# A change to a kernel

A Trainium2 kernel in raw Bass. Each change is traced through the code before it is run; then its result is given, and at the end why.

## The inputs

From the reference program:

~~~python
D_MODEL = 1024
BATCH = 1
SEQ = 256
DEPTH = 2
CTX_LEN = 256
GRID_W = 64
EPS = 1e-6
N_MOD = 9
D_FF = 2816
FNET_GROUPS = 4
FNET_GROUP_DIM = 128
FNET_DIM = FNET_GROUPS * FNET_GROUP_DIM
NA_HEADS = 8
NA_HEAD_DIM = 64
NA_DIM = NA_HEADS * NA_HEAD_DIM
NA_KH = 8
NA_KW = 16
AB_IN_DIM = FNET_DIM + 3 * NA_DIM
AB_OUT_DIM = FNET_DIM + NA_DIM
MLA_HEADS = 8
MLA_NOPE = 128
MLA_ROPE = 64
MLA_V = 128
MLA_Q_RANK = 384
MLA_KV_RANK = 128
MLA_IN_DIM = MLA_Q_RANK + MLA_KV_RANK + MLA_ROPE
ROPE_BASE = 10000.0
Q_BLOCK = 128
N_EVEN = (DEPTH + 1) // 2
N_ODD = DEPTH // 2
DEPTH_2 = 1
ATTN_GROUPS = ((128, 1), (512, 4), (2048, 16))
N_ATTN_GROUPS = 3
HEADS_PER_GROUP = 8
HEAD_DIM_A = 64
ATTN_GROUP_WIDTH = HEADS_PER_GROUP * HEAD_DIM_A
ATTN_QKV_WIDTH = N_ATTN_GROUPS * ATTN_GROUP_WIDTH
DN_HEADS = 8
DN_HEAD_DIM = 128
DN_WIDTH = DN_HEADS * DN_HEAD_DIM
CONV_WIDTH = 4
CHUNK = 64
N_EXPERT_GROUPS = 4
EXPERTS_PER_GROUP = 4
N_EXPERTS = N_EXPERT_GROUPS * EXPERTS_PER_GROUP
def setup_inputs(seed=0):
    out = dict(first_inputs(seed))
    for name, value in second_inputs(seed + 1).items():
        if name != "x":
            out[name + "_2"] = value
    return out
def setup_inputs(seed=0):
    import zlib
    import numpy as np
    out = dict(_drawn_inputs(seed))
    spreads = {}
    factors = {'norm_g': 3.672,
     'ab_rpb': 8.0,
     'mla_g_q': 8.0,
     'mla_g_kv': 8.0,
     'q_norm_2': 5.176,
     'k_norm_2': 8.0,
     'dn_out_norm_2': 2.88,
     'b_router_group_2': 5.364,
     'b_router_expert_2': 8.0,
     'norm_ple_2': 18.278}
    for name, (base, spread) in spreads.items():
        noise = np.random.default_rng([zlib.crc32(name.encode()), seed]).standard_normal(out[name].shape)
        drawn = base * np.exp(spread * noise) if base else spread * noise
        out[name] = __import__('jax').numpy.asarray(drawn.astype(out[name].dtype))
    for name, factor in factors.items():
        out[name] = (out[name] * factor).astype(out[name].dtype)
    return out
~~~

## The kernel

This version passes the check below. Parts that the changes do not touch are left out, as marked.

~~~python
from contextlib import ExitStack, contextmanager
import numpy as np
import concourse.bass as bass
from concourse import mybir
F32 = mybir.dt.float32
F32R = mybir.dt.float32r
ALU = mybir.AluOpType
ACT = mybir.ActivationFunctionType
AX = mybir.AxisListType
P = 128
D = 1024
KT = D // P
SEQ = 256
TOK = 2 * SEQ
QT = SEQ // P
N_MOD = 9
FF_TILES = 2816 // P
N_EXPERTS = 16
EXP_TILES = N_EXPERTS * 2
EPS = 1e-6
NEG = -1e30
# ... lines 22 to 34 stand in the diff
    ("up2", 44, UNIT, (11, 11, 11, 11)), ("down2", 24, UNIT, (2, 2, 2, 2)),
    ("mla_in", 5, UNIT, (2, 1, 1, 1)), ("mla_uq", 6, 6 * P, (3, 3, 3, 3)),
# ... lines 37 to 47 left out
SIZES = {name: n for name, _, n, _ in STREAM}
FIRST, COUNT, READS = {}, {}, {}
_u, _r = 0, (1, 1, 1, 1)
for _name, _n, _, _g in STREAM:
    FIRST[_name], COUNT[_name], READS[_name] = _u, _n, _r
# ... lines 53 to 64 stand in the diff
    ("norm_ple", KT), ("a_log", 8), ("dt_bias", 8), ("b_router", 20),
# ... lines 66 to 72 left out
    def __init__(self, sem, start=0):
        self.sem, self.base, self.k = sem, start, 0
# ... lines 75 to 85 left out
        for (t, per), s in zip(tallies, starts):
            t.base, t.k = i * per + s, 0
        yield i
        for t, per in tallies:
            assert t.k == per, (t.k, per)
    for (t, per), s in zip(tallies, starts):
        t.base, t.k = s + n * per, 0
# ... lines 93 to 95 left out
    half = (i[:, None] // 64 == i[None, :] // 64).astype(float)
    base = np.concatenate([eye, np.ones((P, P)), half], 1)
# ... lines 98 to 117 left out
    add = [np.where(o, 0.0, NEG) for o in ok]
    by_residue = n.reshape(P, 2).T.reshape(-1)
    add = [a[by_residue][:, by_residue] for a in add]
# ... lines 121 to 124 left out
    up = np.where(i[None, :] >= i[:, None], 0.0, NEG)
# ... lines 126 to 140 left out
def chunk_maker(inputs):
# ... lines 142 to 155 left out
        n, _, kt, _ = a.shape
        per = -(-kt // 8)
# ... lines 158 to 162 left out
    def pack(w, per):
        a = fm(w)
        n, _, kt, _ = a.shape
# ... lines 166 to 175 stand in the diff
    uq = f["mla_w_uq"][0].reshape(384, 8, 192)
    uq = np.concatenate([uq[:, :, :128].reshape(384, 1024), uq[:, :, 128:].reshape(384, 512)], 1)
# ... lines 178 to 184 stand in the diff
        "mla_o": units(f["mla_w_o"][0]),
        "b_qk": units(w_in[:, :3072]), "b_v": moving(w_in[:, 3072:4608]), "b_conv": units(w_in[:, 4608:7680]),
# ... lines 187 to 191 left out
    }
# ... lines 193 to 202 stand in the diff
    feat = lambda a: a.T.reshape(-1, P, a.shape[0]).transpose(1, 0, 2)
    rows = lambda v: np.broadcast_to(v.reshape(1, -1), (P, v.size))
    cond = np.stack([cols(f["c"][0]), cols(f["c_ctx"])], 2).reshape(P, -1)
# ... lines 206 to 228 left out
def build_program(nc, dram, out, last_phase="ple"):
    ctx = ExitStack()
    phases = PHASES[:PHASES.index(last_phase) + 1]
    with ctx:
        def sb(name, shape, dt=F32):
            return ctx.enter_context(nc.sbuf_tensor(name, shape, dt))
# ... lines 235 to 241 stand in the diff
        A = FF_TILES * TOK
# ... lines 243 to 247 left out
        base = sb("base", [P, 3 * P])
# ... lines 249 to 254 left out
        mods = sb("mods", [P, 2 * N_MOD * KT, 2])
        gains = sb("gains", [P, 6, KT, 2])
        cond = sb("cond", [P, KT, 2])
# ... lines 258 to 274 left out
        h_hi, h_lo = (view(h_all[:, j * H:(j + 1) * H], (KT, TOK)) for j in range(2))
# ... lines 276 to 279 left out
        def P_(name):
            a, b = PCOL[name]
            return par[:, a:b]
        lin = ctx.enter_context(nc.psum_tensor("lin", [P, 4, 512], F32))
# ... lines 284 to 289 stand in the diff
        inner_ready = sem("inner_ready")
        vec, act_own = sem("vector_step"), sem("scalar_step")
        made = {}
        def S(name):
            if name not in made:
                made[name] = sem(name)
            return made[name]
        A_U, A_Q, A_K, A_V = (j * 2048 for j in range(4))
        A_DFT, A_BIAS, A_FV, A_P, A_PT, A_OSB = 8192, 9472, 13568, 14592, 16128, 17664
        M_CQ, M_CKV, M_KR, M_QR = 0, 768, 1280, 1792
        M_CQH, M_CQL, M_CKH, M_CKL = 2816, 3584, 4352, 4864
        M_KRR, M_QRR, M_QN, M_KN, M_V, M_P, M_PT, M_ROPE, M_OSB = (
            5376, 5888, 6912, 8960, 13056, 17152, 18688, 20224, 20864)
        B_QK, B_V, B_BANDS, B_SC, B_P, B_PT, B_OSB = 0, 6144, 9216, 10240, 11776, 13312, 14848
        OA_HI, OA_LO = 20480, 21504
# ... lines 305 to 388 left out
        NORMS = {
            "ffn0": (0, TOK, "load"), "mixer_a": (1, TOK, "down0"), "ffn1": (2, TOK, "ab_out"),
            "ffn2": (3, TOK, "down1"), "mla": (4, TOK, "down2"), "ffn3": (5, SEQ, "mla_o"),
            "attn_b": (6, SEQ, "down3"), "moe": (7, SEQ, "b_out"), "ple": (8, SEQ, "exp_down"),
        }
        NORM_AFTER = {src: ph for ph, (_, _, src) in NORMS.items()}
# ... lines 395 to 410 left out
        def norm_shift(n, k, s):
# ... lines 412 to 421 stand in the diff
            view(small[:, 32:48], (2, 8)), view(small[:, 48:64], (2, 8)), view(small[:, 64:80], (2, 8)),
# ... lines 423 to 430 left out
        new_v, state, mixed = W(D_A, 16, P), W(D_T, 8, P), W(D_T + 1024, 8, P)
# ... lines 432 to 440 left out
        def scalar_delta(act, group_norm):
            def conv_high(i, j):
                u0 = FIRST["b_conv"] + j
                slot, u = u0 % SLOTS, i * 4 + u0
                act.wait_ge(raw_loaded[slot], (i + u0 // SLOTS + 1) * 16)
                act.wait_ge(units_done, u - SLOTS + 1)
                act.activation(whi[slot][:, :], raw[slot][:, :], ACT.Copy).then_inc(S("conv_high"), 1)
            def conv_first(i, j):
                w = view(P_("conv_w"), (24, 4))
                w = w[:, 4 * i + j] if isinstance(i, int) else wide(w[:, bass.ds(i * 4 + j, 1)])
                act.wait_ge(units_done, i * 4 + FIRST["b_conv"] + j + 1)
                if not isinstance(i, int) or 4 * i + j >= 2:
                    act.wait_ge(S("conv_done"), i * 4 + j - 1)
                act.activation(gbuf[j % 2][:, 0:SEQ], lin[:, j, 0:SEQ], ACT.Copy, scale=w[:, 3:4]).then_inc(S("conv_first"), 1)
# ... lines 455 to 631 left out
        def vector_moe(dve, own, link):
# ... lines 633 to 668 left out
            for tt in range(2):
                ins = dve.tensor_tensor(combine[:, tt].rearrange("p (g e) -> p g e", g=4),
                                        r_hot[:, tt].unsqueeze(2).broadcast_to([P, 4, 4]),
                                        r_w[:, tt].unsqueeze(1).broadcast_to([P, 4, 4]), ALU.mult)
# ... lines 673 to 712 stand in the diff
            else:
# ... lines 714 to 725 stand in the diff
            "moe": ["exp_up", "exp_down"], "ple": ["ple_gate", "ple_w"],
        }
        @block.sync
        def _(sp):
# ... lines 730 to 736 stand in the diff
        def _(pool):
            for ph in phases:
                if ph == "mixer_a":
                    pool.wait_ge(lin_read[3], READS["down0 end"][3])
                    pool.dma_start(W(A_DFT, 1280), dram["c_dft"]).then_inc(S("dft_in"), 16)
                    pool.dma_start(W(A_BIAS, 4096), dram["bias"].rearrange("p a b c -> p (a b c)")).then_inc(S("bias_in"), 16)
# ... lines 743 to 757 left out
        def _(act):
# ... lines 759 to 762 left out
            def done_here(ins):
                act.wait_ge(act_own, own.inc(ins))
            def norm_root(ph):
                n, cols, src = NORMS[ph]
                for k in range(KT if src == "load" else KT - 1):
                    if src == "load":
# ... lines 769 to 774 stand in the diff
                        ins = act.activation(dst[:, k, 0:cols], x[:, k, 0:cols], ACT.Square, scale=scale)
                    ins.then_inc(S("sq_ready"), 1)
                act.activation(small[:, 16:17], ones[:, 0:1], ACT.Sqrt)
                act.wait_ge(S("mean_ready"), n + 1)
                act.activation(rstd, inv_mean, ACT.Sqrt).then_inc(S("rstd_ready"), 1)
            def norm_high(ph):
                n, cols, _ = NORMS[ph]
# ... lines 782 to 800 left out
                        one(0, j)
# ... lines 802 to 824 stand in the diff
                items = group_norms(kind)
# ... lines 826 to 877 left out
            def high_part(groups, g, g0):
                _, (dv, hi, _) = groups[g]
                act.wait_ge(S("ot_full"), g0 + g + 1)
                act.activation(hi, out_tiles(dv), ACT.Copy).then_inc(S("ot_hi"), 1)
# ... lines 882 to 896 stand in the diff
                    for n in range(12):
                        act.wait_ge(units_done, FIRST["ab_uqk"] + n + 1)
                        act.activation(W(A_U, 12, TOK)[:, n], lin[:, n % 4], ACT.Copy,
                                       scale=NA_SCALE if n // 4 == 1 else 1.0).then_inc(lin_read[n % 4], 1)
                    for b in range(4):
                        act.wait_ge(units_done, FIRST["ab_v"] + 4)
# ... lines 903 to 957 left out
        def _(dve):
            own = Tally(vec)
            item, group = [0], [0]
# ... lines 961 to 976 stand in the diff
                    link(dve.tensor_copy(whi[s][:, 0:n], r[:, 0:n]))
                dve.tensor_tensor(wlo[s][:, 0:n], r[:, 0:n], whi[s][:, 0:n].bitcast(F32), ALU.subtract)\
                    .then_inc(weights_split, 1)
            def begin(stage):
                for j in range(LOOK):
                    split(stage, 0, j)
# ... lines 983 to 990 left out
            def through(stage, turn=None):
                bs, n = body(stage), COUNT[stage]
                whole, rest = divmod(n, bs)
                def one(i, j, last):
                    if last:
                        split_ahead(stage, i * bs + j)
                    else:
# ... lines 998 to 1005 stand in the diff
                else:
                    loops = 0
# ... lines 1008 to 1028 left out
            def norm(ph):
                n, cols, _ = NORMS[ph]
                if n:
                    norm_mean(ph)
                dve.wait_ge(S("rstd_rows"), n + 1)
                for t in range(KT + 1):
                    if t < KT:
                        for s in range(cols // SEQ):
                            c = slice(s * SEQ, (s + 1) * SEQ)
                            rows = rstd_rows[:, c]
                            if ph == "attn_b":
                                link(dve.scalar_tensor_tensor(x[:, t, c], x[:, t, c], P_("final_g")[:, t:t + 1], rows,
                                                              ALU.mult, ALU.mult))
                                rows = rstd_rows[:, SEQ:TOK]
                            ins = dve.scalar_tensor_tensor(W(0, KT, TOK)[:, t, c], x[:, t, c], norm_gain(ph, t, s), rows,
                                                           ALU.mult, ALU.mult)
                        ins.then_inc(S("h_scaled"), 1)
                    if t >= 1:
                        k = t - 1
                        dve.wait_ge(S("h_hi_ready"), 8 * n + k + 1)
                        for s in range(cols // SEQ):
                            c = slice(s * SEQ, (s + 1) * SEQ)
# ... lines 1051 to 1058 stand in the diff
                ins.then_inc(S("squares_added"), 1)
            def last_square(stage, cols):
                d = KT - 1
                for sq, gain in squares_for(NORM_AFTER[stage]):
# ... lines 1063 to 1065 left out
                        xs = sq[:, d, 0:cols]
                    ins = dve.tensor_tensor(sq[:, d, 0:cols], xs, xs, ALU.mult)
# ... lines 1068 to 1076 stand in the diff
                    row = combine_rows[:, bass.ds(i, 1), :].rearrange("p a t -> p (a t)") if not isinstance(i, int) \
                        else combine_rows[:, i]
                    link(dve.tensor_tensor(g, g, row, ALU.mult))
                dve.tensor_tensor(g, g, lin[:, j, 0:cols], ALU.mult).then_inc(lin_read[j], 1)
                dve.wait_ge(lin_read[j], i + READS[stage][j] + 1)
                hi, lo = (e_hi, e_lo) if experts else (a_hi, a_lo)
                at = lambda v: (v[:, t, 0:cols] if isinstance(t, int)
                                else v[:, bass.ds(t, 1), 0:cols].rearrange("p a t -> p (a t)"))
                link(dve.tensor_copy(at(hi), g))
                dve.tensor_tensor(at(lo), g, at(hi).bitcast(F32), ALU.subtract).then_inc(inner_ready, 1)
            def ffn_up(stage, cols):
                def ffn_turn(i, j):
                    if j % 2:
                        inner(stage, cols, i, j)
# ... lines 1091 to 1093 left out
            def add_to_x(stage, j_unit, d, scale_of, cols):
# ... lines 1095 to 1102 stand in the diff
                    xs = x[:, d, t]
# ... lines 1104 to 1169 left out
            def low_part(groups, g, g0):
                _, (dv, hi, lo) = groups[g]
                dve.wait_ge(S("ot_hi"), g0 + g + 1)
                dve.tensor_tensor(lo, out_tiles(dv), hi.bitcast(F32), ALU.subtract).then_inc(S("ot_done"), 1)
            dve.memset(zero[:, :], 0.0)
            link(dve.memset(eps[:, :], EPS))
            for b in range(4):
# ... lines 1177 to 1237 stand in the diff
                    norm(ph)
                    through("ab_uqk")
                    through("ab_v")
                    for b in range(4):
                        dve.wait_ge(lin_read[b], READS["ab_v end"][b])
# ... lines 1243 to 1301 left out
                if ph == "ple":
# ... lines 1303 to 1310 left out
                    for n in range(8):
                        dve.wait_ge(units_done, FIRST["ple_w"] + n // 4 + 1)
                        t = W(8192, 8, SEQ)[:, n]
                        dve.tensor_tensor(t, lin[:, n % 4, 0:SEQ], t, ALU.mult).then_inc(lin_read[n % 4], 1)
# ... lines 1315 to 1318 left out
        @block.tensor
# ... lines 1320 to 1329 stand in the diff
            def stationary(out_, slot, cols, hi, lo, start, stop, norm_of=None):
                for n, c in enumerate(cols):
                    if norm_of:
                        pe.wait_ge(S("h_ready"), 8 * NORMS[norm_of][0] + n + 1)
                    a, b = whi[slot][:, c * P:(c + 1) * P], wlo[slot][:, c * P:(c + 1) * P]
                    pe.matmul(out_, a, hi[n], start=start and n == 0, stop=False)
                    pe.matmul(out_, a, lo[n], start=False, stop=False)
                    ins = pe.matmul(out_, b, hi[n], start=False, stop=stop and n == len(cols) - 1)
                return ins
# ... lines 1339 to 1343 left out
            def norm(ph):
                n, cols, src = NORMS[ph]
                nt = cols // P
                squares = squares_for(ph)
                def add_up(k, start, stop):
                    for q, (sq, _) in enumerate(squares):
                        for c in range(nt):
                            ins = pe.matmul(sum_cols[:, q * nt + c:q * nt + c + 1], sq[:, k, c * P:(c + 1) * P], ones[:, 0:1],
                                            start=start and q == c == 0,
# ... lines 1353 to 1363 stand in the diff
                ins.then_inc(S("sums_done"), 1)
                pe.wait_ge(S("rstd_ready"), n + 1)
                for c in range(nt * len(squares)):
                    ins = pe.matmul(rstd_rows[:, c * P:(c + 1) * P], rstd[:, c:c + 1].to_broadcast([P, P]), ident,
                                    start=True, stop=True)
                ins.then_inc(S("rstd_rows"), 1)
# ... lines 1370 to 1387 left out
            def panels(stage, cols, norm_of=None, beside=None, between=None):
                hi, lo = tiles(h_hi, cols), tiles(h_lo, cols)
                def one(i, j):
# ... lines 1391 to 1406 stand in the diff
                else:
                    for i in range(first, n):
                        for j in range(4):
# ... lines 1410 to 1428 stand in the diff
                    pe.wait_ge(S("mods_copied"), n)
# ... lines 1430 to 1468 stand in the diff
                    g = group[0]
# ... lines 1470 to 1557 left out
                return ins
# ... lines 1559 to 1577 stand in the diff
                if ph == "mixer_a":
                    panels("ab_uqk", TOK, ph)
                    for j in range(4):
                        slot = ready("ab_v", 0, j)
# ... lines 1582 to 1811 left out
    dram = {n: nc.dram_tensor(n, a.shape, mybir.dt.from_np(a.dtype), kind="ExternalInput").ap() for n, a in arrays.items()}
# ... lines 1813 to 1817 left out
~~~

## The check

Each version is built for the chip and then run in the instruction-level simulator with its race detector on. The run must end, and the outputs must be finite and agree with the reference within bounds. A version can fail by a data race, a semaphore race, a deadlock, NaN or inf, wrong values, a read of memory that it has not written, or a refusal by the build. The simulator fills memory that was never written with NaN and refuses most reads of bytes that still belong to an earlier tile.

## Change 1, to the kernel above

~~~diff
--- before.py
+++ after.py
@@ -22,13 +22,11 @@
 UNIT = 8 * P
 SLOTS = 4
 LOOK = 3
-MIX_LOOK = 2
 FIRST_GROUP = 3
 NA_SCALE = 64 ** -0.5
 MLA_SCALE = 192 ** -0.5
 STREAM = [
-    ("ada", 24, UNIT, (0, 0, 0, 0)), ("mix", 160, UNIT, (10, 10, 10, 10)),
-    ("up0", 4, UNIT, (1, 1, 1, 1)), ("down0", 24, UNIT, (2, 2, 2, 2)),
+    ("up0", 44, UNIT, (11, 11, 11, 11)), ("down0", 24, UNIT, (2, 2, 2, 2)),
     ("ab_uqk", 12, UNIT, (3, 3, 3, 3)), ("ab_v", 4, UNIT, (1, 1, 1, 1)),
     ("ab_out", 8, UNIT, (2, 2, 2, 2)),
     ("up1", 44, UNIT, (11, 11, 11, 11)), ("down1", 24, UNIT, (2, 2, 2, 2)),
@@ -53,12 +51,51 @@
     _u, _r = _u + _n, tuple(a + b for a, b in zip(_r, _g))
     READS[_name + " end"] = _r
 NEXT_STAGE = {a[0]: b[0] for a, b in zip(STREAM, STREAM[1:])}
-N_ADA = 2 * 9 * D // 1536
-ADA_UNITS = 12
-ADA_FIRST = COUNT["ada"] // ADA_UNITS
-MIX_TURNS = COUNT["mix"] // 16
-SPLIT0 = N_ADA * ADA_UNITS
-assert ADA_FIRST + MIX_TURNS == N_ADA and ADA_FIRST * 1536 == 3 * D
+def body(stage):
+    return 12 if stage.startswith("down") else 16 if stage == "exp_down" else 4
+N_ADA = 2 * 9 * D // 2048
+PAIRS = 8 * N_ADA
+REGIONS = (("up0", "down0"), ("up1", "down1"))
+REGION_PAIRS = (PAIRS - 8) // len(REGIONS)
+POSITION = {name: (r, COUNT[region[0]] if name == region[1] else 0) for r, region in enumerate(REGIONS) for name in region}
+def pair_after(stage, j):
+    if stage not in POSITION:
+        return None
+    r, at = POSITION[stage]
+    m, odd = divmod(at + j - 2, 2)
+    return None if odd or not 0 <= m < REGION_PAIRS else 8 + r * REGION_PAIRS + m
+def group_after(stage, j):
+    p = pair_after(stage, j) if j >= 0 else None
+    return p // 8 if p is not None and p % 8 == 7 else None
+def load_order():
+    order = [("pair", p) for p in range(8)]
+    for name, n, _, _ in STREAM:
+        r, at = POSITION.get(name, (None, 0))
+        for j in range(n):
+            q = at + j
+            if r is not None and q >= 6 and q % 2 == 0:
+                order.append(("pair", 8 + r * REGION_PAIRS + (q - 6) // 2))
+            order.append((name, j))
+        if r is not None and at:
+            order.append(("pair", 8 + (r + 1) * REGION_PAIRS - 1))
+    return order
+def load_plan():
+    holder, loads, plan = [None] * SLOTS, [0] * SLOTS, {}
+    for name, j in load_order():
+        if name == "pair":
+            b = j % 2 if j < 8 else 1
+            slots = (2 * b, 2 * b + 1)
+        else:
+            slots = ((POSITION[name][1] + j) % 2 if name in POSITION else (FIRST[name] + j) % SLOTS,)
+        waits = sorted({holder[q] for q in slots if holder[q]})
+        for q in slots:
+            holder[q] = (name, j)
+        if name != "pair":
+            loads[slots[0]] += 1
+        plan[name, j] = (slots[0], loads[slots[0]], waits)
+    return plan
+PLAN = load_plan()
+PAIR_LOADS = {p: sum(1 for o in range(p + 1) if (o % 2 if o < 8 else 1) == (p % 2 if p < 8 else 1)) for p in range(PAIRS)}
 PARAMS = [
     ("cond", KT * 2), ("ada_b", 2 * N_MOD * KT), ("norm_g", 6 * KT), ("final_g", KT), ("g_q", 3), ("g_kv", 1),
     ("norm_mix", KT), ("q_norm", 1), ("k_norm", 1), ("conv_w", 24 * 4), ("dn_norm", 1), ("norm_ffn", KT),
@@ -166,10 +203,9 @@
         a = a.reshape(n // per, per, P, kt, P).transpose(0, 2, 1, 3, 4)
         return np.ascontiguousarray(a).reshape(n // per, P, per * kt * P)
     def by_group(w):
-        a = w.reshape(2, KT, P, -1).transpose(1, 2, 0, 3).reshape(KT, P, N_ADA, 3, 512)
-        return a.transpose(2, 0, 3, 1, 4).reshape(-1, 2, P, 512).transpose(0, 2, 1, 3).reshape(-1, P, UNIT)
+        a = w.reshape(2, KT, P, -1).transpose(1, 2, 0, 3).reshape(KT, P, N_ADA, 2048)
+        return np.ascontiguousarray(a.transpose(2, 0, 1, 3)).reshape(PAIRS, P, 2048)
     f = inputs
-    ada = by_group(f["ada_w"])
     w_in = f["w_in_2"][0]
     ab, ml = f["ab_w_in"][0], f["mla_w_in"][0]
     rope_w = ml[:, 512:]
@@ -178,7 +214,6 @@
     eg = f["w_expert_gate_2"][0].reshape(16, D, 256).transpose(1, 0, 2).reshape(D, 4096)
     eu = f["w_expert_up_2"][0].reshape(16, D, 256).transpose(1, 0, 2).reshape(D, 4096)
     out = {
-        "ada": ada[:COUNT["ada"]],
         "ab_uqk": units(ab[:, :1536]), "ab_v": moving(ab[:, 1536:]), "ab_out": units(f["ab_w_out"][0]),
         "mla_in": units(np.concatenate([ml, rope_w], 1)),
         "mla_uq": pack(uq, 2), "mla_uk": pack(f["mla_w_uk"][0], 4), "mla_uv": moving(f["mla_w_uv"][0], 512, 1),
@@ -193,10 +228,9 @@
     for n in range(4):
         out[f"up{n}"] = up(f["ffn_w_gate"][n // 2, n % 2], f["ffn_w_up"][n // 2, n % 2])
         out[f"down{n}"] = down(f["ffn_w_down"][n // 2, n % 2])
-    mixed = out["up0"][:4 * MIX_TURNS].reshape(4 * MIX_TURNS, 1, P, UNIT)
-    out["mix"] = np.concatenate([mixed, ada[COUNT["ada"]:].reshape(4 * MIX_TURNS, 3, P, UNIT)], 1)
-    out["up0"] = out["up0"][4 * MIX_TURNS:]
-    return {k: v.reshape(COUNT[k], P, SIZES[k]) for k, v in out.items()}
+    out = {k: v.reshape(COUNT[k], P, SIZES[k]) for k, v in out.items()}
+    out["ada"] = by_group(f["ada_w"])
+    return out
 def host_inputs(inputs):
     f = {k: np.asarray(v) for k, v in inputs.items()}
     cols = lambda v: v.reshape(-1, P).T
@@ -235,7 +269,8 @@
         def sem(name):
             return ctx.enter_context(nc.semaphore(name))
         x = sb("x", [P, KT, TOK])
-        raw = [sb(f"raw{s}", [P, UNIT]) for s in range(SLOTS)]
+        raw_all = sb("raw_all", [P, SLOTS * UNIT])
+        raw = [raw_all[:, s * UNIT:(s + 1) * UNIT] for s in range(SLOTS)]
         whi = [sb(f"whi{s}", [P, UNIT], F32R) for s in range(SLOTS)]
         wlo = [sb(f"wlo{s}", [P, UNIT], F32R) for s in range(SLOTS)]
         H = KT * TOK
@@ -284,6 +319,8 @@
         pair = [ctx.enter_context(nc.psum_tensor(f"pair{j}", [P, 2, 512], F32)) for j in range(2)]
         norm_bank = pair[1][:, 1]
         raw_loaded = [sem(f"raw_loaded{s}") for s in range(SLOTS)]
+        pair_loaded = [sem(f"pair_loaded{b}") for b in range(2)]
+        pairs_done = sem("pairs_done")
         weights_split = sem("weights_split")
         units_done = sem("units_done")
         lin_read = [sem(f"lin_read{b}") for b in range(4)]
@@ -412,10 +449,6 @@
             return mod(n // 3, (0, 3, 6)[n % 3], k, s) if n < 6 else zero[:, :]
         def mod(layer, m, k, s):
             return mods[:, layer * 72 + m * 8 + k, s:s + 1]
-        def body(stage):
-            return 12 if stage.startswith("down") else 16 if stage in ("exp_down", "mix") else 4
-        def step(stage):
-            return 4 if stage == "mix" else 1
         def width(stage, j):
             return 6 * P if stage.startswith("down") and j % 3 == 2 else SIZES[stage]
         beta, alpha, minus_abs, soft, decay_rate, gate = (
@@ -673,40 +706,37 @@
             ins.then_inc(S("combine_ready"), 1)
             dve.wait_ge(S("comb_read"), 8)
         block = ctx.enter_context(nc.Block())
+        def unit_waits(sp, stage, j):
+            for name, n in PLAN[stage, j][2]:
+                if name == "pair":
+                    sp.wait_ge(pairs_done, n + 1)
+                else:
+                    sp.wait_ge(weights_split, FIRST[name] + n + 1)
+        def load_pair(sp, p):
+            b = p % 2 if p < 8 else 1
+            unit_waits(sp, "pair", p)
+            sp.dma_start(raw_all[:, 2 * b * UNIT:2 * (b + 1) * UNIT], dram["w_ada"][p]).then_inc(pair_loaded[b], 16)
         def load_unit(sp, stage, i, j):
-            bs = body(stage)
-            u0 = FIRST[stage] + j
             n = width(stage, j)
-            u = i * bs + u0
-            first = isinstance(i, int) and i == 0
-            if stage == "ada" and first:
-                pass
-            elif stage == "ada" or (stage == "mix" and (j % 4 or (first and j == 0))) or (stage == "up0" and j % 4):
-                sp.wait_ge(units_done, u - SLOTS + 1)
-            elif stage == "mix":
-                sp.wait_ge(weights_split, i * 4 + j // 4)
-            elif stage == "up0":
-                sp.wait_ge(weights_split, 4 * MIX_TURNS)
+            slot = PLAN[stage, j][0]
+            if isinstance(i, int):
+                u = i * body(stage) + j
+                slot = PLAN[stage, u][0]
+                unit_waits(sp, stage, u)
+                src = dram["w_" + stage][u][:, 0:n]
             else:
-                sp.wait_ge(weights_split, u - SLOTS + 1 - SPLIT0)
-            src = dram["w_" + stage][bass.ds(i * bs + j, 1)].rearrange("a p n -> p (a n)")[:, 0:n]
-            sp.dma_start(raw[u0 % SLOTS][:, 0:n], src).then_inc(raw_loaded[u0 % SLOTS], 16)
+                sp.wait_ge(weights_split, i * body(stage) + (FIRST[stage] + j - SLOTS + 1))
+                src = dram["w_" + stage][bass.ds(i * body(stage) + j, 1)].rearrange("a p n -> p (a n)")[:, 0:n]
+            sp.dma_start(raw[slot][:, 0:n], src).then_inc(raw_loaded[slot], 16)
         def load_stage(sp, stage):
             bs = body(stage)
             whole, rest = divmod(COUNT[stage], bs)
-            first = 0
-            if stage == "mix":
-                load_unit(sp, stage, 0, 0)
-                turn = lambda i, n: [load_unit(sp, stage, i, j if j % 4 else j + 4) for j in range(16) if j < 12 or j % 4 or n]
-                turn(0, 1)
-                with sp.Fori(1, MIX_TURNS - 1) as i:
-                    turn(i, 1)
-                return turn(MIX_TURNS - 1, 0)
-            if stage == "ada":
-                for j in range(bs):
-                    load_unit(sp, stage, 0, j)
-                first = 1
+            first = 1
+            for j in range(min(bs, COUNT[stage])):
+                load_unit(sp, stage, 0, j)
             if whole - first >= 2:
+                for u in range(bs, whole * bs):
+                    assert PLAN[stage, u][2] == [(stage, u - SLOTS)] and PLAN[stage, u][0] == PLAN[stage, u % bs][0]
                 with sp.Fori(first, whole) as i:
                     for j in range(bs):
                         load_unit(sp, stage, i, j)
@@ -714,12 +744,17 @@
                 for i in range(first, whole):
                     for j in range(bs):
                         load_unit(sp, stage, i, j)
-            for j in range(rest):
+            for j in range(rest if whole else 0):
                 load_unit(sp, stage, whole, j)
-        TILE0 = {"up0": 2 * MIX_TURNS}
-        INNER = {"mix": 0, "up0": 2 * MIX_TURNS, "up1": FF_TILES, "up2": 2 * FF_TILES, "up3": 3 * FF_TILES, "exp_up": 4 * FF_TILES}
+        def load_region(sp, r):
+            for name, j in load_order():
+                if name == "pair" and 0 <= j - 8 - r * REGION_PAIRS < REGION_PAIRS:
+                    load_pair(sp, j)
+                elif name in REGIONS[r]:
+                    load_unit(sp, name, j // body(name), j % body(name))
+        INNER = {"up0": 0, "up1": FF_TILES, "up2": 2 * FF_TILES, "up3": 3 * FF_TILES, "exp_up": 4 * FF_TILES}
         PHASE_STAGES = {
-            "ada": ["ada"], "ffn0": ["mix", "up0", "down0"], "mixer_a": ["ab_uqk", "ab_v", "ab_out"],
+            "ada": [], "ffn0": ["up0", "down0"], "mixer_a": ["ab_uqk", "ab_v", "ab_out"],
             "ffn1": ["up1", "down1"], "ffn2": ["up2", "down2"],
             "mla": ["mla_in", "mla_uq", "mla_uk", "mla_uv", "mla_o"], "ffn3": ["up3", "down3"],
             "attn_b": ["b_qk", "b_v"], "delta": ["b_conv", "b_z", ], "merge": ["b_gates", "branch_a", "branch_b", "b_out"],
@@ -730,7 +765,12 @@
             for name, dst in (("params", par[:, :]), ("c_base", base[:, :])):
                 sp.dma_start(dst, dram[name]).then_inc(S("params_in"), 16)
             sp.dma_start(x[:, :, :], dram["x_t"]).then_inc(S("x_in"), 16)
+            for p in range(8):
+                load_pair(sp, p)
             for ph in phases:
+                if ph in ("ffn0", "ffn1"):
+                    load_region(sp, int(ph[3]))
+                    continue
                 for stage in PHASE_STAGES[ph]:
                     load_stage(sp, stage)
         @block.gpsimd
@@ -769,6 +809,10 @@
                         if k == 0:
                             act.wait_ge(S("x_in"), 16)
                     else:
+                        if src in POSITION:
+                            for j in range(3 * k - 1, 3 * k + 2):
+                                if group_after(src, j) is not None:
+                                    copy_modulations(group_after(src, j))
                         act.wait_ge(lin_read[k % 4], READS[src][k % 4] + k // 4 + 1)
                     for dst, gain in squares_for(ph):
                         scale = 1.0 if gain is None else gain[:, k:k + 1]
@@ -802,23 +846,21 @@
             def ffn_turn(stage, cols, i):
                 for j in range(2):
                     g = 2 * j
-                    act.wait_ge(units_done, i * (4 * step(stage)) + FIRST[stage] + g * step(stage) + 1)
+                    act.wait_ge(units_done, i * 4 + FIRST[stage] + g + 1)
                     act.wait_ge(inner_ready, i * 2 + INNER[stage] + j + 1)
                     act.activation(gbuf[j][:, 0:cols], lin[:, g, 0:cols], ACT.Silu).then_inc(lin_read[g], 1)
+                    if stage in POSITION and group_after(stage, 4 * i + g) is not None:
+                        copy_modulations(group_after(stage, 4 * i + g))
             def ffn(stage, cols):
-                if COUNT[stage] == 4:
-                    return ffn_turn(stage, cols, 0)
-                with act.Fori(0, COUNT[stage] // (4 * step(stage))) as i:
+                if stage in POSITION:
+                    for i in range(COUNT[stage] // 4):
+                        ffn_turn(stage, cols, i)
+                    return
+                with act.Fori(0, COUNT[stage] // 4) as i:
                     ffn_turn(stage, cols, i)
-                    if stage == "mix":
-                        copy_modulations(i + ADA_FIRST)
             def copy_modulations(n):
-                at = FIRST["ada"] + n * ADA_UNITS if isinstance(n, int) else None
-                if at is None:
-                    act.wait_ge(units_done, (n - ADA_FIRST) * 16 + FIRST["mix"] + 16)
-                else:
-                    act.wait_ge(units_done, at + ADA_UNITS)
-                if not (isinstance(n, int) and n == 0):
+                act.wait_ge(pairs_done, 8 * n + 8)
+                if n:
                     act.wait_ge(S("ada_turned"), n)
                 act.activation(ada_row[:, :], pair[0][:, 0], ACT.Copy).then_inc(S("ada_copied"), 1)
             def group_norm(kind):
@@ -882,15 +924,12 @@
             act.wait_ge(S("params_in"), 32)
             act.activation(cond[:, :, :], view(P_("cond"), (KT, 2)), ACT.Silu).then_inc(S("cond_ready"), 1)
             norm_root("ffn0")
-            for n in range(ADA_FIRST):
-                copy_modulations(n)
+            copy_modulations(0)
             for ph in phases:
                 if ph in NORMS:
                     if ph != "ffn0":
                         norm_root(ph)
                     norm_high(ph)
-                if ph == "ffn0":
-                    ffn("mix", TOK)
                 if ph in ("ffn0", "ffn1", "ffn2", "ffn3"):
                     ffn("up" + ph[3], TOK if ph != "ffn3" else SEQ)
                 if ph == "mixer_a":
@@ -961,16 +1000,20 @@
             def link(ins):
                 dve.wait_ge(vec, own.inc(ins))
             def split(stage, i, j):
-                bs, st = body(stage), step(stage)
-                j, i = j % (bs // st), i + j // (bs // st)
-                u0 = FIRST[stage] + j * st
-                u, s, n = i * bs + u0, j % SLOTS if stage == "mix" else u0 % SLOTS, width(stage, j)
-                r = raw[u0 % SLOTS]
-                dve.wait_ge(raw_loaded[u0 % SLOTS], (i * (bs // SLOTS) + u0 // SLOTS + 1) * 16)
-                if stage == "up0":
-                    dve.wait_ge(units_done, FIRST["mix"] + 16 * (MIX_TURNS - 1) + 4 * j + 1)
+                bs = body(stage)
+                j, i = j % bs, i + j // bs
+                u0 = FIRST[stage] + j
+                u, s, n = i * bs + u0, u0 % SLOTS, width(stage, j)
+                if isinstance(i, int):
+                    slot, loads, _ = PLAN[stage, i * bs + j]
                 else:
-                    dve.wait_ge(units_done, u - SLOTS * st + 1)
+                    slot, loads, _ = PLAN[stage, j]
+                    assert all(PLAN[stage, k][:2] == (slot, loads + k // SLOTS - j // SLOTS) for k in range(j, COUNT[stage], bs))
+                    loads = i * (bs // SLOTS) + loads
+                r = raw[slot]
+                dve.wait_ge(raw_loaded[slot], loads * 16)
+                if not isinstance(u, int) or u >= SLOTS:
+                    dve.wait_ge(units_done, u - SLOTS + 1)
                 if stage == "b_conv" and not (isinstance(i, int) and i == 0 and j < LOOK):
                     dve.wait_ge(S("conv_high"), i * 4 + j - LOOK + 1)
                 else:
@@ -998,8 +1041,10 @@
                         split(stage, i, j + LOOK)
                     if turn:
                         turn(i, j)
+                    if isinstance(i, int) and group_after(stage, i * bs + j - 2) is not None:
+                        take_modulations(group_after(stage, i * bs + j - 2))
                 loops = whole - 1 if rest == 0 else whole - (1 if rest < LOOK else 0)
-                if loops >= 2:
+                if loops >= 2 and stage not in POSITION:
                     with counted(dve, loops, (own, per_turn(stage, turn))) as i:
                         for j in range(bs):
                             one(i, j, False)
@@ -1051,8 +1096,7 @@
                             ins = dve.scalar_tensor_tensor(h_lo[:, k, c], W(0, KT, TOK)[:, k, c], norm_shift(n, k, s),
                                                            h_hi[:, k, c].bitcast(F32), ALU.add, ALU.subtract)
                         ins.then_inc(S("h_ready"), 1)
-            def add_squares(stage, d, cols):
-                ph = NORM_AFTER[stage]
+            def add_squares(ph, d, cols):
                 for sq, _ in squares_for(ph):
                     dve.wait_ge(S("sq_ready"), squares_before(ph) + d + 1)
                     ins = dve.tensor_tensor(sq[:, 0, 0:cols], sq[:, 0, 0:cols], sq[:, d, 0:cols], ALU.add)
@@ -1068,9 +1112,9 @@
                 ins.then_inc(S("last_squared"), 1)
             def inner(stage, cols, i, j):
                 p = j // 2
-                t = i * 2 + (p + TILE0.get(stage, 0))
+                t = i * 2 + p
                 experts = stage == "exp_up"
-                dve.wait_ge(units_done, i * (4 * step(stage)) + FIRST[stage] + j * step(stage) + 1)
+                dve.wait_ge(units_done, i * 4 + FIRST[stage] + j + 1)
                 dve.wait_ge(lin_read[j - 1], i + READS[stage][j - 1] + 1)
                 g = gbuf[p][:, 0:cols]
                 if experts:
@@ -1095,8 +1139,8 @@
                 b = d % 4
                 if d >= 2:
                     if d > 2:
-                        dve.wait_ge(S("squares_added"), 6 * (NORMS[NORM_AFTER[stage]][0] - 1) + d - 2)
-                    add_squares(stage, d - 1, cols)
+                        dve.wait_ge(S("squares_added"), 7 + 6 * (NORMS[NORM_AFTER[stage]][0] - 1) + d - 2)
+                    add_squares(NORM_AFTER[stage], d - 1, cols)
                 dve.wait_ge(units_done, j_unit + 1)
                 for s in range(cols // SEQ):
                     t = slice(s * SEQ, (s + 1) * SEQ)
@@ -1177,61 +1221,36 @@
                 dve.sem_inc(lin_read[b], 1)
             dve.sem_inc(inner_ready, 2)
             dve.memset(pair[0][:, 0], 0.0).then_inc(S("sums_cleared"), 1)
+            for k in range(1, KT):
+                if k > 1:
+                    dve.wait_ge(S("squares_added"), k - 1)
+                add_squares("ffn0", k, TOK)
             norm_mean("ffn0")
+            MADE_OF = {0: ([(0, 0)], []), 1: ([], [(0, 2)]), 2: ([(0, 1)], []), 3: ([(0, 2)], []), 4: ([], [(0, 8)]),
+                       5: ([(1, 0)], [(1, 2)]), 6: ([(1, 1)], []), 7: ([], []), 8: ([(1, 2)], [(1, 8)])}
             def take_modulations(n):
                 dve.wait_ge(S("ada_turned"), n + 1)
-                src = pair[0][:, 1].rearrange("p (c g r) -> p g c r", c=4, g=4)[:, 0:3, :, 0:2]
-                dst = mods[:, bass.ds(n * 12, 12), :].rearrange("p (g c) s -> p g c s", g=3)
-                dve.tensor_copy(dst, src).then_inc(S("mods_copied"), 1)
-            def finish_modulations(t0, t1, scales, halved):
-                link(dve.tensor_tensor(mods[:, t0:t1, :], mods[:, t0:t1, :],
-                                       P_("ada_b")[:, t0:t1].unsqueeze(2).broadcast_to([P, t1 - t0, 2]), ALU.add))
-                for layer, n in scales:
-                    r = layer * 72 + (1, 4, 7)[n] * 8
-                    g = P_("norm_g")[:, (layer * 3 + n) * 8:(layer * 3 + n) * 8 + 8].unsqueeze(2).broadcast_to([P, 8, 2])
-                    link(dve.scalar_tensor_tensor(gains[:, layer * 3 + n], mods[:, r:r + 8, :], 1.0, g, ALU.add, ALU.mult))
+                src = pair[0][:, 1].rearrange("p (c g r) -> p g c r", c=4, g=4)[:, :, :, 0:2]
+                dst = mods[:, 16 * n:16 * n + 16, :]
+                dve.tensor_copy(dst.rearrange("p (g c) s -> p g c s", g=4), src).then_inc(S("mods_copied"), 1)
+                dve.wait_ge(S("mods_copied"), n + 1)
+                link(dve.tensor_tensor(dst, dst, P_("ada_b")[:, 16 * n:16 * n + 16].unsqueeze(2).broadcast_to([P, 16, 2]), ALU.add))
+                scales, halved = MADE_OF[n]
+                for layer, k in scales:
+                    r = layer * 72 + (1, 4, 7)[k] * 8
+                    g = P_("norm_g")[:, (layer * 3 + k) * 8:(layer * 3 + k) * 8 + 8].unsqueeze(2).broadcast_to([P, 8, 2])
+                    link(dve.scalar_tensor_tensor(gains[:, layer * 3 + k], mods[:, r:r + 8, :], 1.0, g, ALU.add, ALU.mult))
                 for layer, m in halved:
                     r = layer * 72 + m * 8
                     link(dve.tensor_scalar(mods[:, r:r + 8, :], mods[:, r:r + 8, :], 0.5, None, ALU.mult))
-            for n in range(ADA_FIRST):
-                take_modulations(n)
-            dve.wait_ge(S("mods_copied"), ADA_FIRST)
+            begin("up0")
             dve.wait_ge(S("params_in"), 32)
-            finish_modulations(0, 12 * ADA_FIRST, [(0, 0)], [(0, 2)])
-            def mix():
-                def turn(i, last):
-                    for j in range(4):
-                        if not last or j < 4 - MIX_LOOK:
-                            split("mix", i, j + MIX_LOOK)
-                        else:
-                            split("up0", 0, j - (4 - MIX_LOOK))
-                        if j % 2:
-                            inner("mix", TOK, i, j)
-                        if j == 1 and not (isinstance(i, int) and i == 0):
-                            take_modulations(i + (ADA_FIRST - 1))
-                turn(0, False)
-                starts = own.value
-                with dve.Fori(1, MIX_TURNS - 1) as i:
-                    own.base, own.k = i * 6 + (starts - 6), 0
-                    turn(i, False)
-                    assert own.k == 6
-                own.base, own.k = starts + 6 * (MIX_TURNS - 2), 0
-                turn(MIX_TURNS - 1, True)
-                take_modulations(N_ADA - 1)
-                dve.wait_ge(S("mods_copied"), N_ADA)
-                finish_modulations(12 * ADA_FIRST, 144, [(0, 1), (0, 2), (1, 0), (1, 1), (1, 2)], [(0, 8), (1, 2), (1, 8)])
+            take_modulations(0)
             for ph in phases:
                 if ph.startswith("ffn"):
                     n = ph[3]
                     layer, m, cols = int(n) // 2, (2, 8)[int(n) % 2], TOK if ph != "ffn3" else SEQ
-                    if n == "0":
-                        for j in range(MIX_LOOK):
-                            split("mix", 0, j)
                     norm(ph)
-                    if n == "0":
-                        mix()
-                        for j in range(MIX_LOOK, LOOK):
-                            split("up0", 0, j)
                     ffn_up("up" + n, cols)
                     down("down" + n, cols, layer, m)
                 if ph == "mixer_a":
@@ -1320,10 +1339,7 @@
         def _(pe):
             item, group, squares = [0], [0], [0]
             def ready(stage, i, j):
-                if stage == "mix":
-                    pe.wait_ge(weights_split, i * 4 + j + 1)
-                    return j
-                pe.wait_ge(weights_split, i * body(stage) + (FIRST[stage] + j - SPLIT0 + 1))
+                pe.wait_ge(weights_split, i * body(stage) + (FIRST[stage] + j + 1))
                 return (FIRST[stage] + j) % SLOTS
             def bank_free(stage, b, nth):
                 pe.wait_ge(lin_read[b], nth + READS[stage][b])
@@ -1353,11 +1369,10 @@
                                             stop=stop and (q, c) == (len(squares) - 1, nt - 1))
                     return ins
                 if src == "load":
-                    for k in range(KT):
-                        pe.wait_ge(S("sq_ready"), k + 1)
-                        ins = add_up(k, k == 0, k == KT - 1)
+                    pe.wait_ge(S("squares_added"), 7)
+                    ins = add_up(0, True, True)
                 else:
-                    pe.wait_ge(S("squares_added"), 6 * n)
+                    pe.wait_ge(S("squares_added"), 7 + 6 * n)
                     add_up(0, True, False)
                     pe.wait_ge(S("last_squared"), n)
                     ins = add_up(KT - 1, False, True)
@@ -1391,16 +1406,20 @@
                     slot = ready(stage, i, j)
                     bank_free(stage, j % 4, i)
                     stationary(lin[:, j % 4, 0:cols], slot, range(KT), hi, lo, True, True).then_inc(units_done, 1)
+                    if isinstance(i, int):
+                        modulations_after(stage, 4 * i + j)
                 n = COUNT[stage] // 4
                 first = 0
                 if norm_of:
                     first_group(stage, cols, norm_of, beside)
+                    for j in range(FIRST_GROUP):
+                        modulations_after(stage, j)
                     if between:
                         between()
                     for j in range(FIRST_GROUP, 4):
                         one(0, j)
                     first = 1
-                if n - first > 1:
+                if n - first > 1 and stage not in POSITION:
                     with pe.Fori(first, n) as i:
                         for j in range(4):
                             one(i, j)
@@ -1410,19 +1429,21 @@
                             one(i, j)
             def tiles(v, cols):
                 return [v[:, k, 0:cols] for k in range(KT)]
-            def sum_modulations(n, u):
-                at = FIRST["ada"] + u if isinstance(n, int) and n < ADA_FIRST else FIRST["mix"] + u // 3 * 4 + u % 3 + 1
-                s = at % SLOTS
-                turn = at // SLOTS + 1 + (3 * n if isinstance(n, int) and n < ADA_FIRST else 0)
-                if isinstance(n, int) and n < ADA_FIRST:
-                    pe.wait_ge(raw_loaded[s], turn * 16)
-                else:
-                    pe.wait_ge(raw_loaded[s], (n - ADA_FIRST) * 64 + turn * 16)
-                for half in range(2):
-                    k, b = divmod(2 * u + half, 3)
-                    ins = pe.matmul(pair[0][32 * b:32 * b + 2, 0], cond[:, k, :], raw[s][:, half * 512:(half + 1) * 512],
-                                    start=k == 0, stop=k == KT - 1)
-                ins.then_inc(units_done, 1)
+            def sum_modulations(p):
+                n, k = divmod(p, 8)
+                b = p % 2 if p < 8 else 1
+                pe.wait_ge(pair_loaded[b], PAIR_LOADS[p] * 16)
+                if n and k == 0:
+                    pe.wait_ge(S("ada_copied"), n)
+                for g in range(4):
+                    at = 2 * b * UNIT + 512 * g
+                    ins = pe.matmul(pair[0][32 * g:32 * g + 2, 0], cond[:, k, :], raw_all[:, at:at + 512], start=k == 0, stop=k == 7)
+                ins.then_inc(pairs_done, 1)
+            def modulations_after(stage, j):
+                if pair_after(stage, j) is not None:
+                    sum_modulations(pair_after(stage, j))
+                if group_after(stage, j - 1) is not None:
+                    turn_modulations(group_after(stage, j - 1))
             def turn_modulations(n):
                 pe.wait_ge(S("ada_copied"), n + 1)
                 if not (isinstance(n, int) and n == 0):
@@ -1430,39 +1451,30 @@
                 for c in range(4):
                     ins = pe.transpose(pair[0][:, 1, c * P:(c + 1) * P], ada_row[:, c * P:(c + 1) * P], ident)
                 ins.then_inc(S("ada_turned"), 1)
-            def mix():
-                hi, lo = tiles(h_hi, TOK), tiles(h_lo, TOK)
-                def turn(i):
-                    first = isinstance(i, int)
-                    for j in range(4):
-                        slot = ready("mix", i, j)
-                        bank_free("mix", j, i)
-                        stationary(lin[:, j], slot, range(KT), hi, lo, True, True, "ffn0" if first and j == 0 else None)\
-                            .then_inc(units_done, 1)
-                        if j == 0 and not first:
-                            turn_modulations(i + (ADA_FIRST - 1))
-                        for u in range(3 * j, 3 * j + 3):
-                            sum_modulations(i + ADA_FIRST, u)
-                turn(0)
-                with pe.Fori(1, MIX_TURNS) as i:
-                    turn(i)
-                turn_modulations(N_ADA - 1)
             def ffn(up, down_, cols, beside=None, between=None):
                 panels(up, cols, NORM_OF[up], beside, between)
                 hi, lo = (e_hi, e_lo) if up == "exp_up" else (a_hi, a_lo)
                 total = EXP_TILES if up == "exp_up" else FF_TILES
                 per = COUNT[down_] // KT
-                with pe.Fori(0, 2) as i:
+                def four(i):
                     for d in range(4):
                         bank_free(down_, d, i)
                         for j in range(per):
                             slot = ready(down_, i, d * per + j)
                             ks = list(range(8 * j, min(total, 8 * j + 8)))
                             if d == 0:
-                                pe.wait_ge(inner_ready, INNER[up] - TILE0.get(up, 0) + ks[-1] + 1 + 2)
+                                pe.wait_ge(inner_ready, INNER[up] + ks[-1] + 1 + 2)
                             stationary(lin[:, d, 0:cols], slot, range(len(ks)), [hi[:, k, 0:cols] for k in ks],
                                        [lo[:, k, 0:cols] for k in ks], j == 0, j == per - 1).then_inc(units_done, 1)
-            NORM_OF = {"up0": None, "up1": "ffn1", "up2": "ffn2", "up3": "ffn3", "exp_up": "moe"}
+                            if isinstance(i, int):
+                                modulations_after(down_, (4 * i + d) * per + j)
+                if down_ in POSITION:
+                    four(0)
+                    four(1)
+                else:
+                    with pe.Fori(0, 2) as i:
+                        four(i)
+            NORM_OF = {"up0": "ffn0", "up1": "ffn1", "up2": "ffn2", "up3": "ffn3", "exp_up": "moe"}
             def group_norm(kind):
                 items = group_norms(kind)
                 for sources, mat, _, _ in items:
@@ -1559,19 +1571,13 @@
             pe.wait_ge(S("cond_ready"), 1)
             pe.wait_ge(S("params_in"), 32)
             pe.wait_ge(S("sums_cleared"), 1)
-            for n in range(ADA_FIRST):
-                if n:
-                    pe.wait_ge(S("ada_copied"), n)
-                for u in range(ADA_UNITS):
-                    sum_modulations(n, u)
-                if n == 0:
-                    norm("ffn0")
-                turn_modulations(n)
+            for p in range(8):
+                sum_modulations(p)
+            norm("ffn0")
+            turn_modulations(0)
             for ph in phases:
                 if ph in NORMS and ph != "ffn0":
                     norm(ph)
-                if ph == "ffn0":
-                    mix()
                 if ph.startswith("ffn"):
                     n = ph[3]
                     ffn("up" + n, "down" + n, SEQ if n == "3" else TOK)
~~~

### Trace

1. Hunks in order.
- Constants: `ada` and `mix` leave STREAM; up0 becomes 44 units; `pair_after`, `group_after`, `load_order` and `PLAN` assign slots, load counts and waits.
- Host: `by_group` packs ada as 72 blocks of [128, 2048].
- SBUF: `raw_all` replaces four raw buffers. Semaphores `pair_loaded`, `pairs_done` are added.
- SP: `load_pair`, `load_unit` by PLAN, `load_region` for ffn0 and ffn1.
- ACT: `copy_modulations` is called from `norm_root` and `ffn_turn`, plus once at the start.
- DVE: `split` takes loads from PLAN; ffn0 squares are added on DVE; `take_modulations` finishes each group.
- PE: `sum_modulations(p)`, `modulations_after`, unrolled region stages; `squares_added` starts 7 higher.

2. Pair numbering. N_ADA = 18432/2048 = 9, PAIRS = 72, REGION_PAIRS = 32. With q = at + j over 44 + 24 = 68 units, pair m follows q = 2m + 2, so q runs from 2 to 64. Groups end at m = 7, 15, 23, 31, that is q = 16, 32, 48, 64. In region 0 those are groups 1 to 4; the last two fall in down0 at j = 4 and j = 20.

3. Load order. Pair m is queued before unit 2m + 6, and m = 31 after unit 67. Can SP block PE? For m = 7: PE needs it after unit 16. SP reaches it after unit 19, which waits for the split of unit 17, which waits `units_done` 14. Pair 14 (m = 6) is summed after unit 14. For m = 31: SP passes unit 67 after the split of 65, which needs `units_done` 62; pair 38 is summed after unit 62. Both are met before unit 64 finishes, so the loads do not block.

4. Slots. Early pairs alternate slots 0,1 and 2,3; region pairs use 2,3 and region units 0,1. Unit 0 waits for pair 6 through `pairs_done` 7; unit 2 waits for the split of unit 0. Pair 8 waits for `pairs_done` 8. Each overwrite follows its reader's count.

5. Ada layout. Group n column 512g + 128c + p sits in quadrant g of `pair[0][:, 0]`, and after the transpose at column 128c + 32g + r. `dst` uses g outer and c inner, so tile 16n + 4g + c is right. Rows 96 to 97 are the new output; the Trainium skill on TensorE permits output starts at 0/32/64/96, and on PSUM it keeps `first_mm` clears to the quadrants written, so the four groups do not disturb each other.

6. MADE_OF. Group n holds modulation rows 2n and 2n + 1. Gain (0,0) uses row 1 in group 0, (0,1) row 4 in group 2, (0,2) row 7 in group 3; layer 1 row 1 is global 10, in group 5; (1,2) is global 16, group 8. The halved rows 2, 8, 11 and 17 are in groups 1, 4, 5, 8. All agree.

7. Squares of ffn0. Seven `add_squares` increments for k = 1 to 7 meet PE's wait for 7. Later norms add six each, matching `7 + 6 * n` and DVE's `7 + 6 * (n - 1) + d - 2`.

8. First group handed over inside up0, q = 16. ACT at i = 4, g = 0 runs `copy_modulations(1)`, waiting `pairs_done` 16 and `ada_turned` 1. PE at q = 17 runs `turn_modulations(1)`, waiting `ada_copied` 2. DVE at q = 18 takes it on `ada_turned` 2. Pair 16 at q = 18 waits `ada_copied` 2 before reusing the bank. The chain moves. q = 32 is likewise at g = 0 of i = 8.

9. Groups that end in down0. Does ACT copy both? In `norm_root` the loop is `for k in range(KT if src == "load" else KT - 1)`, so for src down0 k = 0 to 6. Inside: `for j in range(3 * k - 1, 3 * k + 2)`. k = 0 covers -1 to 1; k = 1 covers 2 to 4, so j = 4 (group 3) is copied, on `pairs_done` 32. k = 6 covers 17 to 19. The value j = 20 would need k = 7, which the loop does not reach.

10. Is group 4 copied anywhere else before PE needs it? The remaining calls are `copy_modulations(0)` and the one in `ffn_turn`, which tests up stages at `4 * i + g` up to 42. After the k loop ACT goes on to the Sqrt warm-up and `act.wait_ge(S("mean_ready"), n + 1)`. No copy of group 4 is in the printed text of `norm_root` after the loop.

11. Follow PE. At down0 j = 20 `sum_modulations(39)` runs. At j = 21 `modulations_after` finds `group_after("down0", 20)` = 4 and calls `turn_modulations(4)`, with `pe.wait_ge(S("ada_copied"), n + 1)`, a wait for 5. Copies made are groups 0, 1, 2, 3, a count of 4. PE stops after unit 21 of down0.
DVE at j = 22 wants `ada_turned` 5, and the last tile of down0 wants units 22 and 23 from PE. ACT waits for `mean_ready`, which follows PE's norm sums for mixer_a; PE cannot reach them. Every engine in the cycle waits for another.

12. Region 1 has the same shape: q = 64 is down1 j = 20, group 8, and `norm_root("ffn2")` would miss it too.

13. A second place: `conv_high` is unchanged and waits `raw_loaded[slot]` at `(i + u0 // SLOTS + 1) * 16`. That assumed one load per slot every four units. Now each region gives slots 0 and 1 34 loads instead of 17, and slots 2 and 3 none. By b_conv, slots 2 and 3 are 34 loads short and slots 0 and 1 34 ahead. On a short slot ACT waits for a count that SP cannot reach, because the next load of that slot waits for `weights_split`, which for b_conv waits on `conv_high`. On a slot that is ahead the wait no longer covers the DMA. Both lie far after down0.

14. Other new loops. `load_stage` peels trip 0, and for a stage shorter than its body `rest if whole else 0` avoids a second load. `split` in a loop asserts its slot and load pattern. The shared list that names `w_ada` in DRAM is in lines left out; nothing printed contradicts it.

15. Ranking. The missing copy of group 4 is certain on every schedule and comes in the first feed-forward, well before the count fault in `conv_high`. No earlier race or wrong value was found in steps 3 to 8. The forecast is a hang in down0, with PE waiting for `ada_copied` 5.

Verdict before the run: it deadlocks (chance of passing: 3 in 100).

### Result

The version deadlocked.

~~~text
DeadlockException: Deadlock detected!
simulate(): machine quiescent with 20 timeline(s) still parked — deadlock:
  core 0 I-1221: parked on SemWait { wait: SyncWait { sync_type: semaphore, id: 112, ant_name: Some("lin_read3"), wait_mode: sem_ge_imm, wait_value: Some(14), wait_reg: None }, receive_overhead_ns: 8 }
  core 0 I-1366: parked on SemWait { wait: SyncWait { sync_type: semaphore, id: 129, ant_name: Some("mean_ready"), wait_mode: sem_ge_imm, wait_value: Some(2), wait_reg: None }, receive_overhead_ns: 8 }
  core 0 I-17925: parked on SemWait { wait: SyncWait { sync_type: semaphore, id: 107, ant_name: Some("weights_split"), wait_mode: sem_ge_reg, wait_value: None, wait_reg: Some("SP_tmp_304") }, receive_overhead_ns: 0 }
[cut]
~~~

## Trying a fix

Steps 9 to 12 name it: `mean_ready` 2 is mixer_a's `n + 1`, where ACT stands without copying group 4; `lin_read3` 14 is down0's last tile. The rest is cut. The new copies follow the `k` loop, for both regions. Step 13's stale load count in `conv_high` is mended too.

~~~diff
--- before.py
+++ after.py
@@ -476,5 +476,5 @@
                 u0 = FIRST["b_conv"] + j
                 slot, u = u0 % SLOTS, i * 4 + u0
-                act.wait_ge(raw_loaded[slot], (i + u0 // SLOTS + 1) * 16)
+                act.wait_ge(raw_loaded[slot], (i + PLAN["b_conv", j][1]) * 16)
                 act.wait_ge(units_done, u - SLOTS + 1)
                 act.activation(whi[slot][:, :], raw[slot][:, :], ACT.Copy).then_inc(S("conv_high"), 1)
@@ -819,4 +819,8 @@
                         ins = act.activation(dst[:, k, 0:cols], x[:, k, 0:cols], ACT.Square, scale=scale)
                     ins.then_inc(S("sq_ready"), 1)
+                if src in POSITION:
+                    for j in range(3 * (KT - 1) - 1, COUNT[src]):
+                        if group_after(src, j) is not None:
+                            copy_modulations(group_after(src, j))
                 act.activation(small[:, 16:17], ones[:, 0:1], ACT.Sqrt)
                 act.wait_ge(S("mean_ready"), n + 1)
~~~

After the square of tile 6, ACT waits for `pairs_done` 40, which PE reaches after unit 20, and its copy brings `ada_copied` to 5. PE turns, DVE takes at j = 22, and down1 follows alike for group 8. In `conv_high` the planned count grows by one per trip, as in `split`, for j past 3 too. The risk is a left-out reader of the old load or square counts, or a race in a later phase that the hang hid. Chance of passing: 77 in 100.

The patched version passed the check.

The pass confirms that both regions now finish, with group 8 copied by ACT in `norm_root("ffn2")` while PE still has the last units of down1 to do, and that the run gets through `b_conv`. The patch cures the fault and gives up nothing of the change; each added copy stands before the `mean_ready` wait, and no barrier is added. The `conv_high` hunk was not run alone, so its need is shown by the code only. The patched version was not run on a chip.

## Why change 1 failed

The rule comes from the code: a `wait_ge` whose increment sits behind it in a cycle is never met, so each group that PE turns needs its own copy on ACT. Before the change `copy_modulations(i + ADA_FIRST)` stood in ACT's loop over `mix`, once per turn, and no group ended in a down stage. A chip would hang too; the Trainium skill on hangs names unsatisfiable semaphore waits as a cause.

The trace in hindsight. The forecast of a hang in down0 was right, and steps 9 to 11 decided it.

The failing run did not reach what steps 12 and 13 describe. Step 13's counts hold by the code: two regions put raw slots 0 and 1 34 loads ahead and 2 and 3 34 short. Step 14 left the `w_ada` name to lines left out; the pass of the patched version shows that the name resolves.

To carry over. When work is spread over loop positions by a formula, list every position each engine's loop handles, above all where one loop stops a trip early. Also re-derive every hand-written load count when the slot assignment moves into a table.
